# A change to a kernel

A Trainium2 kernel in raw Bass. Each change is traced through the code before it is run; then its result is given, and at the end why.

## The inputs

From the reference program:

~~~python
D_MODEL = 1024
BATCH = 1
SEQ = 512
DEPTH = 1
CHUNK = 64
Q_BLOCK = 128
ROPE_THETA = 500000.0
EPS = 1e-6
NEG = -1e30
MLA_HEADS = 8
MLA_Q_LORA = 384
MLA_KV_LORA = 256
MLA_NOPE = 64
MLA_ROPE = 32
MLA_V = 64
DSA_HEADS = 8
DSA_HEAD_DIM = 64
DSA_ROT = DSA_HEAD_DIM // 4
IDX_HEADS = 8
IDX_DIM = 64
IDX_ROT = IDX_DIM // 4
DSA_TOPK_MAX = 256
N_GROUPS = 8
EXPERTS_PER_GROUP = 4
N_EXPERTS = N_GROUPS * EXPERTS_PER_GROUP
EXPERT_FF = 256
TOPK_IN_GROUP = 2
IN_SIZES = (
    MLA_Q_LORA,
    MLA_KV_LORA,
    MLA_ROPE,
    DSA_HEADS * DSA_HEAD_DIM,
    DSA_HEADS * DSA_HEAD_DIM,
    DSA_HEADS * DSA_HEAD_DIM,
    IDX_HEADS * IDX_DIM,
    IDX_DIM,
    IDX_HEADS,
    D_MODEL,
    D_MODEL,
)
IN_WIDTH = sum(IN_SIZES)
N_META = 16
CONV_WIDTH = D_MODEL
CONV_KERNEL = 31
RWKV_HEAD = 64
RWKV_HEADS = D_MODEL // RWKV_HEAD
RWKV_WIDTH = RWKV_HEADS * RWKV_HEAD
DECAY_LORA = 64
ICLR_LORA = 64
GATE_LORA = 160
D_FF = 2816
FFN_KERNEL = 3
ALPHA = (2.0 * DEPTH) ** 0.25
def setup_inputs(seed=0):
    out = dict(first_inputs(seed))
    for name, value in second_inputs(seed + 1).items():
        if name != "x":
            out[name + "_2"] = value
    return out
def setup_inputs(seed=0):
    import zlib
    import numpy as np
    out = dict(_drawn_inputs(seed))
    spreads = {}
    factors = {'mla_q_norm_g': 2.944, 'b_router_group': 2.857, 'b_router_expert': 3.609}
    for name, (base, spread) in spreads.items():
        noise = np.random.default_rng([zlib.crc32(name.encode()), seed]).standard_normal(out[name].shape)
        drawn = base * np.exp(spread * noise) if base else spread * noise
        out[name] = __import__('jax').numpy.asarray(drawn.astype(out[name].dtype))
    for name, factor in factors.items():
        out[name] = (out[name] * factor).astype(out[name].dtype)
    return out
~~~

## The kernel

This version passes the check below. Parts that the changes do not touch are left out, as marked.

~~~python
from contextlib import ExitStack
import numpy as np
import concourse.bass as bass
from concourse import mybir
F32 = mybir.dt.float32
F32R = mybir.dt.float32r
ALU = mybir.AluOpType
ACT = mybir.ActivationFunctionType
AX = mybir.AxisListType.X
P = 128
D = 1024
KD = D // P
T1 = 512
META = 16
T2 = T1 + META
T3 = T1 + 4
O3 = T2 - T3
RING = 4
# ... lines 19 to 22 left out
HEADS = 8
NOPE, ROPE_D = 64, 32
HD = 64
# ... lines 26 to 33 left out
CH = 64
SLAB_COUNTS = [
# ... lines 36 to 51 left out
PARAM_COLS = [
    ("norm_mix_g", 8), ("mla_q_norm_g", 3), ("mla_kv_norm_g", 2), ("norm_ffn_g", 8), ("final_norm_g", 8),
# ... lines 54 to 60 stand in the diff
    PCOL[_name] = _n
    _n += _c
N_PARAMS = _n
CONST0 = [("ident", P), ("mean1024", P), ("ones64", P), ("mean64", P), ("eps", 4)]
# ... lines 65 to 77 left out
EPS_RMS, EPS_LN, EPS_GN = 0, 1, 2
# ... lines 79 to 95 left out
        half = rot // 2
# ... lines 97 to 116 left out
    c2 = np.zeros((P, N2), f)
# ... lines 118 to 129 left out
    full = np.zeros((kt * P, nt, P), w.dtype)
# ... lines 131 to 142 left out
def lay_out(a):
# ... lines 144 to 176 left out
    slabs = np.concatenate([s[name] for name, _ in SLAB_COUNTS])
# ... lines 178 to 183 left out
    cols = {n: col(a[n]) for n in ("norm_mix_g", "mla_q_norm_g", "mla_kv_norm_g", "norm_ffn_g", "final_norm_g")}
    for n in ("ln_in_g", "ln_in_b", "b_gate", "conv_dw_b", "conv_ln_g", "conv_ln_b", "w0", "a0", "k_k", "k_a",
              "r_k", "lnx_g", "lnx_b", "ln1_g", "ln1_b", "ln2_g", "ln2_b"):
        cols[n] = col(a[n + "_2"])
    cols["mu"] = col(mu)
    cols["conv_dw"] = a["conv_dw_2"][0].reshape(TAPS, 8, P).transpose(2, 1, 0).reshape(P, -1)
# ... lines 190 to 196 stand in the diff
    c0, c1, c2 = shape_constants()
    return {
        "x_t": np.ascontiguousarray(a["x"][0].reshape(T1, 8, P).transpose(2, 1, 0)),
# ... lines 200 to 211 stand in the diff
        first_sems = []
        def sem(name, first=None):
            count[0] += 1
            if first is None:
                return top.enter_context(nc.semaphore(name))
            first_sems.append(nc.alloc_semaphore(name=name))
            return first_sems[-1]
        def sbt(ctx, name, shape, dt=F32):
            return ctx.enter_context(nc.sbuf_tensor(name, shape, dt))
        def block():
            return nc.Block(no_gpsimd_drain=True)
# ... lines 223 to 226 left out
        moe_d = nc.dram_tensor("moe_rows", [T1 + P, D], F32, kind="Internal").ap()
        acc = [top.enter_context(nc.psum_tensor(f"acc{j}", [P, 2, 512], F32)) for j in range(4)]
        ring = [sbt(top, f"ring{j}", [P, 1024]) for j in range(RING)]
        par = sbt(top, "par", [P, N_PARAMS])
# ... lines 231 to 234 left out
        def link(e, eng, ins):
            c = chains[e]
            c[1] += 1
            ins.then_inc(c[0], 1)
            eng.wait_ge(c[0], c[1])
        def k0(name, n=P, at=0):
            return c0[:, C0[name] + at:C0[name] + at + n]
        def pcol(name, k, rows=P):
            return par[0:rows, PCOL[name] + k:PCOL[name] + k + 1]
        def A(j, t, rows=P, r0=0):
            n = len(halves(t))
            return acc[j][r0:r0 + rows, 0:n, 0:t // n]
# ... lines 247 to 252 left out
        def load_slabs(sp, name=None):
# ... lines 254 to 267 left out
        hi_made, lo_made = sem("slab_hi_made"), sem("slab_lo_made")
        x_hi, x_lo, x_count = sem("x_hi_made"), sem("x_lo_made"), [0]
        x_scaled, x_full, fin_count = sem("x_scaled"), sem("x_full"), [0]
        split_rank = {}
# ... lines 272 to 275 left out
        def slab_range(*names):
            table = dict(SLAB_COUNTS)
            return [SLAB0[m] + i for m in names for i in range(table[m])]
        class Weights:
# ... lines 280 to 288 left out
            def act(self, act, n):
# ... lines 290 to 295 left out
                if n - self.depth >= self.first:
                    act.wait_ge(*freed_by[n - self.depth])
                nc.scalar.activation(self.hi[n % self.depth][:, :], ring[n % RING][:, :], ACT.Copy).then_inc(hi_made, 1)
            def pool(self, pool, n):
                if self.next_low is not None and n < self.next_low:
                    return
# ... lines 302 to 307 stand in the diff
                self.act(act, n)
# ... lines 309 to 317 left out
            def all_pool(self, pool, names):
                for n in slab_range(*names):
                    self.pool(pool, n)
                pool.wait_ge(lo_made, split_rank[n] + 1)
            def wait(self, pe, n):
                pe.wait_ge(lo_made, split_rank[n] + 1)
                return self.hi[n % self.depth], self.lo[n % self.depth]
        class Operand:
# ... lines 326 to 329 left out
            def start(self, x, finish=None):
                self.x, self.base, self.finish = x, x_count[0], finish
                x_count[0] += self.kt
                if finish:
                    self.fin = fin_count[0]
                    fin_count[0] += self.kt
            def act(self, act, first=0, end=None):
                for k in range(first, end or self.kt):
# ... lines 338 to 340 left out
                    scaling, func, gain, bias = self.finish
# ... lines 342 to 348 left out
            def low(self, dve, k):
                dve.wait_ge(x_hi, self.base + k + 1)
                if self.finish:
                    dve.wait_ge(x_full, self.fin + k + 1)
                nc.vector.tensor_tensor(self.lo[:, k, :], self.x(k), self.hi[:, k, :].bitcast(F32),
                                        ALU.subtract).then_inc(x_lo, 1)
# ... lines 355 to 420 left out
        def normalize(tag, src, dst, kt, t, mean, gain, bias=None, eps=EPS_RMS, func=None, sent=None, left=None, enter=None, split=None):
# ... lines 422 to 427 left out
            with ExitStack() as ctx:
# ... lines 429 to 431 left out
                with block() as b:
                    if enter:
                        @b.sync
                        def _(sp):
                            enter[0](sp)
# ... lines 437 to 454 left out
                        def _(pool):
                            for n in split[0].ahead(split[1]):
                                split[0].pool(pool, n)
                    @b.scalar
                    def _(act):
# ... lines 460 to 472 left out
                        nc.scalar.activation(fold(std[:, :], t), A(1, t), ACT.Sqrt,
                                             bias=k0("eps", 1, eps)).then_inc(rooted, 1)
                        if centre and not left:
                            for k in range(kt):
                                wait(act, scaled, k + 1)
                                ins = nc.scalar.activation(dst(k), dst(k), func or ACT.Identity, scale=gain(k),
                                                           bias=bias(k))
# ... lines 480 to 482 left out
                    def _(dve):
# ... lines 484 to 492 left out
                        elif centre:
                            wait(dve, centred, kt)
                            wait(dve, squared, kt)
                            for k in range(kt):
                                nc.vector.tensor_tensor(dst(k), dst(k), rstd[:, :], ALU.mult).then_inc(scaled, 1)
                        else:
                            for k in range(kt):
                                nc.vector.scalar_tensor_tensor(out=dst(k), in0=src(k), scalar=gain(k),
                                                               in1=rstd[:, :], op0=ALU.mult, op1=ALU.mult)
                    if sent:
                        @b.sync
                        def _(sp):
                            done, stored, to = sent
                            for k in range(kt):
# ... lines 507 to 515 stand in the diff
                    return c1[:, C1[name] + at:C1[name] + at + n]
                h = sbt(c1x, "h", [P, KD, T1])
                c0_here = sem("c0_here", True)
                x_here = [sem(f"x_here{k}", True) for k in range(KD)]
                def load(sp):
                    sp.dma_start(c0[:, :], const0).then_inc(c0_here, 16)
                    for k in range(KD):
                        sp.dma_start(xt[:, k, :], x_t[:, k, :]).then_inc(x_here[k], 16)
                    sp.dma_start(par[:, :], params_d).then_inc(loaded, 16)
                    load_slabs(sp)
                    sp.dma_start(c1[:, :], const1).then_inc(c1_here, 16)
                    sp.wait_ge(loaded, 16)
# ... lines 528 to 532 left out
                with ExitStack() as mix:
                    mix_rstd = sbt(mix, "mix_rstd", [P, T1])
                    normalize("mix", lambda k: xt[:, k, :], lambda k: h[:, k, :], KD, T1, k0("mean1024"),
                              None, left=mix_rstd, enter=(load, arrived))
# ... lines 537 to 609 stand in the diff
            vb = sbt(att, "vb", [P, 4, 512])
            wi = sbt(att, "wi", [P, 4, HEADS])
# ... lines 612 to 616 left out
            def rotated(dve, swapped, sined, cosed, roped, i, x, kind, prod):
# ... lines 618 to 620 left out
                nc.vector.tensor_tensor(prod[i % 2][0:rows, :], prod[i % 2][0:rows, :],
                                        k1("sin96" if kind else "sin64", T1)[0:rows, :], ALU.mult).then_inc(sined, 1)
                nc.vector.tensor_tensor(x, x, k1("cos96" if kind else "cos64", T1)[0:rows, :], ALU.mult).then_inc(cosed, 1)
                dve.wait_ge(sined, i + 1)
                dve.wait_ge(cosed, i + 1)
                nc.vector.tensor_tensor(x, x, prod[i % 2][0:rows, :], ALU.add).then_inc(roped, 1)
# ... lines 627 to 631 left out
            with ExitStack() as px:
                hx = Operand(px, "in", KD, T1)
# ... lines 634 to 729 left out
                    def _(pool):
                        w.all_pool(pool, in_names + ["v_b"])
                    @b.sync
                    def _(sp):
                        load_slabs(sp, "v_b")
# ... lines 735 to 800 left out
                    def _(pool):
                        w.all_pool(pool, g_names)
                    @b.sync
                    def _(sp):
                        load_slabs(sp, "g_b")
# ... lines 806 to 836 left out
                def _(dve):
                    for i in range(8):
                        dve.wait_ge(up_out, i + 1)
                        rotated(dve, swapped, sined, cosed, roped, i, qa[0:96, i, :], 1, prod)
                @b.gpsimd
                def _(pool):
                    for hd in range(HEADS):
                        link("pool", pool, nc.gpsimd.tensor_copy(ka[64:96, hd, :], kr[64:96, :]))
                @b.sync
                def _(sp):
                    load_slabs(sp, "w_uv")
# ... lines 848 to 862 left out
                def _(pe):
                    pe_tiles(pe, w, "w_o_a", 4, KD, ax, T1, oy_ready, oy_out)
                    pe_tiles(pe, w, "w_o_b", 4, KD, bx, T1, oy_ready, oy_out, first=8)
                @b.scalar
                def _(act):
                    w.begin(act, ["w_o_a"], ax, bx)
                    w.all_act(act, ["w_o_a", "w_o_b"])
                    for n in w.ahead("w_out"):
                        w.act(act, n)
# ... lines 872 to 888 left out
                def _(pool):
                    w.all_pool(pool, ["w_o_a", "w_o_b"])
                    for n in w.ahead("w_out"):
                        w.pool(pool, n)
                @b.sync
                def _(sp):
                    load_slabs(sp, "w_o_b")
# ... lines 896 to 910 left out
                        nc.tensor.matmul(acc[1][64:96, 1, :], k0("mean1024", 32), sq[k % 4][:, :], start=(k == 0),
                                         stop=(k == KD - 1)).then_inc(tallied, 1)
# ... lines 913 to 929 left out
                def _(dve):
                    yx.dve(dve)
                    for i in range(8):
                        dve.wait_ge(xo_ready, i + 1)
                        nc.vector.tensor_tensor(xt[:, i, :], xt[:, i, :], acc[i % 4][:, 0, :],
                                                ALU.add).then_inc(xo_out, 1)
                @b.gpsimd
                def _(pool):
                    w.all_pool(pool, ["w_out"])
                @b.sync
                def _(sp):
                    load_slabs(sp, "w_out")
        attend_sems = [sem("att_" + n, True) for n in ("s_ready", "s_out", "probs", "scaled", "pt_ready", "pt_out", "o_ready", "o_out")]
        def attend(kinds, w):
            s_ready, s_out, probs, scaled, pt_ready, pt_out, o_ready, o_out = attend_sems
            pairs = [(kind, qt, i) for kind in kinds for qt in range(4) for i in range(HEADS // 2)]
            NP = len(pairs)
            two = range(2)
            with ExitStack() as ax, block() as b:
# ... lines 949 to 1004 left out
                    def normal(p):
                        for h_ in two:
                            dve.wait_ge(probs, 2 * p + h_ + 1)
                            link("dve", dve, nc.vector.reciprocal(one(ri, p, h_), one(rs, p, h_)))
                            nc.vector.tensor_scalar(scr(p, h_), scr(p, h_), one(ri, p, h_), None, ALU.mult).then_inc(scaled, 1)
# ... lines 1010 to 1015 left out
                def _(act):
                    def exps(p):
                        scale = pairs[p][0][4]
                        for h_ in two:
                            act.wait_ge(s_out, 2 * p + h_ + 1)
                            link("act", act, nc.scalar.activation(one(nm, p, h_), one(mx, p, h_), ACT.Copy, scale=-scale))
                            nc.scalar.activation(scr(p, h_), scr(p, h_), ACT.Exp, bias=one(nm, p, h_),
                                                 scale=scale, accum_out=one(rs, p, h_)).then_inc(probs, 1)
# ... lines 1024 to 1029 left out
                    def store(p):
                        o, qt, i = pairs[p][0][5], pairs[p][1], pairs[p][2]
                        for h_ in two:
                            act.wait_ge(o_ready, 2 * p + 2)
                            nc.scalar.activation(o[64 * h_:64 * h_ + 64, i, qt * P:(qt + 1) * P], obank(p, h_),
                                                 ACT.Copy).then_inc(o_out, 1)
# ... lines 1036 to 1046 left out
                    act.wait_ge(o_out, 2 * NP)
                @b.gpsimd
# ... lines 1049 to 1058 stand in the diff
                df, e1 = sbt(rx, "rt_df", [P, 4, 8]), sbt(rx, "rt_e1", [P, 4, 8])
# ... lines 1060 to 1065 left out
                rstd, dummy = sbt(rx, "rt_rstd", [P, 4]), sbt(rx, "rt_dummy", [P, 2])
                cleared, lgt_made, lg_turned = sem("rt_cleared", True), sem("rt_lgt_made", True), sem("rt_lg_turned", True)
                rooted, inverted = sem("rt_rooted", True), sem("rt_inverted", True)
# ... lines 1069 to 1072 left out
                def _(sp):
                    sp.dma_start(rb[:, :], router_bias.to_broadcast([P, 40])).then_inc(biased, 16)
                    for t in range(4):
                        sp.wait_ge(parted, 2 * t + 2)
                        sp.dma_start(tok_d[t * P:(t + 1) * P, :], h_tok[:, t, :]).then_inc(kept, 16)
                    sp.dma_start(tok_d[T1:T1 + P, :], h_tok[:, 3, :]).then_inc(kept, 16)
                    sp.wait_ge(kept, 80)
                @b.gpsimd
                def _(pool):
                    nc.gpsimd.memset(lgt[:, :], 0.0).then_inc(cleared, 1)
                    pool.wait_ge(cleared, 1)
                @b.tensor
                def _(pe):
                    pe.wait_ge(lgt_made, 2)
                    for tok in range(4):
                        mm = nc.tensor.transpose(by_token[:, tok, :], lgt[:, tok * P:(tok + 1) * P], k0("ident")[0:96, 0:96])
                    mm.then_inc(lg_turned, 1)
                    for i in range(8):
                        if i >= 4:
                            pe.wait_ge(parted, i - 3)
                        tok, half = i // 2, i % 2
                        for q in range(4):
                            mm = nc.tensor.transpose(acc[i % 4][:, 0, q * P:(q + 1) * P],
                                                     h[:, 4 * half + q, tok * P:(tok + 1) * P], k0("ident"))
                        mm.then_inc(turned, 1)
                    pe.wait_ge(hot_made, 1)
                    for tok in range(4):
                        for t in range(tok + 1):
                            nc.tensor.matmul(acc[3][:, 1, 8 * tok:8 * tok + 8], k1("before" if t == tok else "ones"),
                                             hot[:, t, :], start=(t == 0), stop=(t == tok))
# ... lines 1103 to 1108 stand in the diff
                    L = lambda ins: link("dve", dve, ins)
                    dve.wait_ge(cleared, 1)
                    v.tensor_copy(lgt[64:96, :], acc[1][64:96, 1, :]).then_inc(lgt_made, 1)
                    dve.wait_ge(rooted, 1)
                    v.reciprocal(rstd[:, :], rstd[:, :]).then_inc(inverted, 1)
# ... lines 1114 to 1120 left out
                    def first_best(x, top, n, rev, tmp, best, signal=None):
# ... lines 1122 to 1125 left out
                        ins = v.tensor_tensor(best, tmp, bc(9, n), ALU.is_equal)
# ... lines 1127 to 1169 left out
                def _(act):
                    act.wait_ge(cleared, 1)
                    nc.scalar.activation(lgt[0:40, :], acc[0][0:40, 1, :], ACT.Copy).then_inc(lgt_made, 1)
                    nc.scalar.activation(dummy[:, 0:1], k0("eps", 1, EPS_RMS), ACT.Sqrt)
                    act.wait_ge(lg_turned, 1)
                    nc.scalar.activation(rstd[:, :], by_token[:, :, 64], ACT.Sqrt, bias=k0("eps", 1, EPS_RMS)).then_inc(rooted, 1)
                    nc.scalar.activation(dummy[:, 1:2], k0("eps", 1, EPS_RMS), ACT.Exp)
                    act.wait_ge(inverted, 1)
                    for i in range(8):
# ... lines 1179 to 1193 stand in the diff
            slab_here = [sem(f"moe_in{j}", True) for j in range(RAW)]
            w_hi, w_lo, w_used = sem("moe_w_hi", True), [sem("moe_w_lo_even", True), sem("moe_w_lo_odd", True)], sem("moe_w_used", True)
            onehot, listed, index_made, index_kept = sem("onehot_made", True), sem("slots_listed", True), sem("index_made", True), sem("index_kept", True)
            unused_found, fetched, x_turned, put_back = sem("unused_found", True), sem("rows_fetched", True), sem("rows_turned", True), sem("rows_back", True)
# ... lines 1198 to 1203 left out
            with ExitStack() as ex, block() as b:
# ... lines 1205 to 1256 left out
                            mm = nc.tensor.transpose(bank(5 + k // 4)[:, k % 4 * P:k % 4 * P + P], rows[:, k * P:(k + 1) * P], k0("ident"))
# ... lines 1258 to 1279 left out
                                mm = nc.tensor.transpose(bank(4)[:, f * P:(f + 1) * P], hid[e % 2][:, f * P:(f + 1) * P], k0("ident"))
# ... lines 1281 to 1437 left out
                def _(pool):
# ... lines 1439 to 1442 left out
                    def body(n, g):
# ... lines 1444 to 1446 left out
                        pool.wait_ge(x_turned, n * 2 + 2)
# ... lines 1448 to 1451 left out
                        nc.gpsimd.indirect_dma_start(moe_d, bass.IndirectOffsetOnAxis(ap=index_y[:, 0:1], axis=0), ys[:, :], None).then_inc(put_back, 16)
                        pool.wait_ge(put_back, n * 16 + 16)
                        pool.sem_inc(y_free, 1)
# ... lines 1455 to 1485 stand in the diff
            with ExitStack() as rx:
                mixers(rx, pool_of_h, h, k2, wa)
            ffn(h, r_at)
        def mixers(rx, pool_of_h, h, k2, wa):
# ... lines 1490 to 1495 left out
            wx = ExitStack()
            with ExitStack() as cx:
# ... lines 1498 to 1500 left out
                glu_ready, glu_sig, glu_out = sem("glu_ready"), sem("glu_sig"), sem("glu_out")
# ... lines 1502 to 1517 stand in the diff
                                return
# ... lines 1519 to 1521 left out
                            nc.scalar.activation(fold(sg[i % 2][:, :], T2), A(2 * i % 4 + 1, T2),
                                                 ACT.Sigmoid).then_inc(glu_sig, 1)
# ... lines 1524 to 1530 stand in the diff
                            nc.vector.tensor_tensor(fold(cp[:, i, TAPS - 1:], T2), fold(sg[i % 2][:, :], T2),
# ... lines 1532 to 1537 stand in the diff
                        load_slabs(sp, "conv_in")
                y1 = lambda q: cp[:, q, 0:T2]
# ... lines 1540 to 1544 left out
                N_MIX = len(rw_dest)
                SLOTS = 2
                csum = lambda q: A(2 + q % 2, T2)
                with ExitStack() as tx, block() as b:
# ... lines 1549 to 1552 left out
                    def _(pe):
                        i = 0
                        for name, n in rw_names:
                            pe_tiles(pe, w, name, KD, n, hx, T2, rw_ready, rw_out, first=i, slots=SLOTS)
                            i += n
                    @b.scalar
                    def _(act):
                        act.wait_ge(zeroed, 4)
                        def take(i):
                            act.wait_ge(rw_ready, i + 1)
                            if i >= N_MIX:
                                act.wait_ge(conv_done, i - N_MIX + 1)
                                act.wait_ge(rw_out, i)
                                nc.scalar.activation(fold(y1(i - N_MIX), T2), A(i % SLOTS, T2), ACT.Sigmoid,
                                                     bias=pcol("b_gate", i - N_MIX)).then_inc(rw_out, 1)
# ... lines 1568 to 1574 left out
                    def _(pool):
                        nc.gpsimd.tensor_scalar(keep[:, :], par[:, o_mu:o_mu + 27], -1.0, 1.0, ALU.mult,
                                                ALU.add).then_inc(zeroed, 1)
                        for i in range(3):
                            nc.gpsimd.memset(sh[i][:, 0:1], 0.0).then_inc(zeroed, 1)
                        w.all_pool(pool, [name for name, n in rw_names])
# ... lines 1581 to 1667 left out
                    def over(j, mat, x, rows=P, start=True, stop=True):
                        for s, (lo, hi) in enumerate(halves(T2)):
                            mm = nc.tensor.matmul(acc[j][0:rows, s, 0:hi - lo], mat, x[:, lo:hi], start=start, stop=stop)
                        return mm
# ... lines 1672 to 1798 left out
                    nc.gpsimd.tensor_copy(own[:, :, :], k0("ident")[0:16, 0:16].unsqueeze(2).to_broadcast([16, 16, 64])).then_inc(owned, 1)
# ... lines 1800 to 1825 left out
        def recurrence(r, k, v, kk, a, o, wc, k2, kk_r):
# ... lines 1827 to 1831 left out
            DIAG = 16
# ... lines 1833 to 1836 left out
            X_, M_, MT_, BACK = 0, 2, 4, 6
            pe_did, act_did, dve_did, pool_did = sem("rec_pe"), sem("rec_act"), sem("rec_dve"), sem("rec_pool")
            TM_A, TM_B, TM_K, TM_V = range(4)
# ... lines 1840 to 1930 left out
            with ExitStack() as nx, block() as b:
# ... lines 1932 to 1935 left out
                X = unit("X")
# ... lines 1937 to 1955 left out
                JOINT = (X_, BACK)
                OUT = (BACK + 1, BACK)
                KEYED = (X_, M_)
# ... lines 1959 to 2481 left out
                    def over(j, mat, x, rows=P, start=True, stop=True):
                        for s, (lo, hi) in enumerate(halves(T3)):
                            mm = nc.tensor.matmul(acc[j][0:rows, s, 0:hi - lo], mat, x[:, lo:hi], start=start, stop=stop)
                        return mm
# ... lines 2486 to 2569 left out
                    nc.gpsimd.tensor_copy(own[:, :, :], k0("ident")[0:16, 0:16].unsqueeze(2).to_broadcast([16, 16, 64])).then_inc(owned, 1)
# ... lines 2571 to 2578 left out
                def _(sp):
                    h_back = sem("gn_h_back")
                    sp.dma_start(h[:, :, :], h_d).then_inc(h_back, 16)
                    load_slabs(sp, "g_up")
                    sp.wait_ge(h_back, 16)
# ... lines 2584 to 2596 left out
                def _(sp):
                    sp.dma_start(y[:, :, :], y_d).then_inc(back, 16)
                    for name in names:
                        load_slabs(sp, name)
                    sp.wait_ge(back, 16)
                @b.tensor
                def _(pe):
                    pe_tiles(pe, w, "gate_b", KD, 8, hx, T3, g_ready, g_out)
                    pe_tiles(pe, w, "rw_out", KD, 8, ox, T3, o_ready, o_out, prior=(g_out, 8))
                    pe_tiles(pe, w, "w_o2", KD, 8, yx, T3, w_ready, w_out, prior=(o_out, 8))
# ... lines 2607 to 2647 left out
        def ffn(h, free_at):
            up_ready, up_read, tapped, silued, hid_made = (sem("ff_" + n) for n in ("up_ready", "up_read", "tapped", "silued", "hid"))
            dn_ready, dn_out, stored = sem("ff_dn_ready"), sem("ff_dn_out"), sem("out_stored")
            with ExitStack() as fx:
# ... lines 2652 to 2666 left out
                    def _(pe):
                        pe_tiles(pe, w, "ffn_up", KD, 2 * NF, hx, T3, up_ready, up_read)
# ... lines 2669 to 2720 left out
                    def _(sp):
                        load_slabs(sp, "ffn_up")
                wux.close()
                with ExitStack() as dx, block() as b:
# ... lines 2725 to 2728 left out
                    def _(pe):
                        pe_tiles(pe, w, "ffn_down", NF, 8, ux, T1, dn_ready, dn_out)
# ... lines 2731 to 2741 left out
                    def _(dve):
                        ux.dve(dve)
                        for i in range(8):
                            dve.wait_ge(dn_ready, i + 1)
                            nc.vector.scalar_tensor_tensor(out=h[:, i, META:], in0=h[:, i, META:], scalar=ALPHA,
                                                           in1=acc[i % 4][:, 0, :], op0=ALU.mult, op1=ALU.add).then_inc(dn_out, 1)
                    @b.gpsimd
                    def _(pool):
                        w.all_pool(pool, ["ffn_down"])
                    @b.sync
                    def _(sp):
                        load_slabs(sp, "ffn_down")
            ht = lambda q: h[:, q, META:]
            normalize("ln2", ht, ht, KD, T1, k0("mean1024"), lambda q: pcol("ln2_g", q), lambda q: pcol("ln2_b", q), EPS_LN,
                      sent=(sem("out_made"), stored, out))
# ... lines 2757 to 2768 stand in the diff
    import concourse.bacc as _bacc
# ... lines 2770 to 2779 left out
~~~

## The check

Each version is built for the chip and then run in the instruction-level simulator with its race detector on. The run must end, and the outputs must be finite and agree with the reference within bounds. A version can fail by a data race, a semaphore race, a deadlock, NaN or inf, wrong values, a read of memory that it has not written, or a refusal by the build. The simulator fills memory that was never written with NaN and refuses most reads of bytes that still belong to an earlier tile.

## Change 1, to the kernel above

~~~diff
--- before.py
+++ after.py
@@ -54,7 +54,7 @@
     ("ln_in_g", 8), ("ln_in_b", 8), ("b_gate", 16), ("conv_dw", 8 * TAPS), ("conv_dw_b", 8),
     ("conv_ln_g", 8), ("conv_ln_b", 8), ("mu", 27), ("w0", 8), ("a0", 8), ("k_k", 8), ("k_a", 8),
     ("r_k", 8), ("lnx_g", 8), ("lnx_b", 8), ("ln1_g", 8), ("ln1_b", 8), ("ffn_dw", 3 * 2 * NF),
-    ("ln2_g", 8), ("ln2_b", 8), ("router", 8 * 40), ("meta", 8 * META),
+    ("ln2_g", 8), ("ln2_b", 8), ("router", 8 * 40),
 ]
 PCOL, _n = {}, 0
 for _name, _c in PARAM_COLS:
@@ -190,7 +190,6 @@
     cols["ffn_dw"] = a["ffn_dw_2"][0].reshape(3, 2 * NF, P).transpose(2, 1, 0).reshape(P, -1)
     r = np.concatenate([a["w_router_group"][0], a["w_router_expert"][0]], 1)
     cols["router"] = r.reshape(8, P, 40).transpose(1, 0, 2).reshape(P, -1)
-    cols["meta"] = a["meta_tokens_2"].reshape(META, 8, P).transpose(2, 1, 0).reshape(P, -1)
     for name, n in PARAM_COLS:
         assert cols[name].shape == (P, n), (name, cols[name].shape)
     params = np.concatenate([cols[name] for name, _ in PARAM_COLS], 1)
@@ -200,12 +199,13 @@
         "slabs": slabs, "moe_slabs": moe, "params": np.ascontiguousarray(params),
         "router_bias": np.concatenate([a["b_router_group"][0], a["b_router_expert"][0]])[None],
         "const0": c0, "const1": c1, "const2": c2,
+        "meta_rows": a["meta_tokens_2"], "final_row": a["final_norm_g"][None],
     }
 def halves(t):
     return [(0, t)] if t <= 512 else [(0, t // 2), (t // 2, t)]
 def fold(ap, t):
     return ap.rearrange("p (h w) -> p h w", h=len(halves(t)))
-def program(nc, x_t, slabs, moe_slabs, params_d, router_bias, const0, const1, const2, out):
+def program(nc, x_t, slabs, moe_slabs, params_d, router_bias, const0, const1, const2, meta_rows, final_row, out):
     top = ExitStack()
     with top:
         count = [0]
@@ -302,6 +302,11 @@
                 self.next_low = n + 1
                 pool.wait_ge(hi_made, split_rank[n] + 1)
                 nc.gpsimd.tensor_tensor(self.lo[n % self.depth][:, :], ring[n % RING][:, :],
+                                        self.hi[n % self.depth][:, :].bitcast(F32), ALU.subtract).then_inc(lo_made, 1)
+            def dve(self, dve, n):
+                self.next_low = n + 1
+                dve.wait_ge(hi_made, split_rank[n] + 1)
+                nc.vector.tensor_tensor(self.lo[n % self.depth][:, :], ring[n % RING][:, :],
                                         self.hi[n % self.depth][:, :].bitcast(F32), ALU.subtract).then_inc(lo_made, 1)
             def begin(self, act, names, *operands):
                 n = slab_range(*names)[0]
@@ -507,9 +512,9 @@
                                 sp.wait_ge(done, k + 1)
                                 sp.dma_start(to[:, k, :], dst(k)).then_inc(stored, 16)
                             sp.wait_ge(stored, 16 * kt)
-        loaded = sem("inputs_loaded")
+        loaded, h_turned = sem("inputs_loaded"), sem("h_turned")
         v_back = sem("v_back")
-        def first_block(xt):
+        def first_block(first, xt):
             with ExitStack() as c1x:
                 c1 = sbt(c1x, "c1", [P, N1])
                 def k1(name, n=P, at=0):
@@ -537,73 +542,109 @@
                     with ExitStack() as att:
                         w_out = attention_part(att, mix, xt, h, k1, mix_rstd, c1_here)
                     out_projection(xt, h, w_out)
+                x1 = first.enter_context(nc.sbuf_tensor("x1_tok", [P, 4, D], F32, side="right"))
                 with ExitStack() as mx:
-                    experts(mx, xt, h, k1)
-        def enter_second(xt, h, c2, root):
-            const2_in = sem("const2_in")
-            scaled, x_sq, x_summed, meaned, centred = (sem("ent_" + n) for n in ("scaled", "x_sq", "x_summed", "meaned", "centred"))
-            y_sq, y_summed, eased, under, rooted = (sem("ent_" + n) for n in ("y_sq", "y_summed", "eased", "under", "rooted"))
+                    experts(mx, xt, x1, h, k1)
+            return x1
+        def enter_second(x1, h, c2, turned):
+            const2_in, meta_in, gain_in = sem("const2_in"), sem("ent_meta_in"), sem("ent_gain_in")
+            came = [sem(f"ent_rows_in{t}") for t in range(4)]
+            added, gained, squared, centred, eased, rooted, normed = (sem("ent_" + n) for n in (
+                "added", "gained", "squared", "centred", "eased", "rooted", "normed"))
+            m_squared, m_centred, m_rooted, m_normed, m_turned, m_out = (sem("ent_meta_" + n) for n in (
+                "squared", "centred", "rooted", "normed", "turned", "out"))
+            bank = lambda i: acc[i // 2][:, i % 2, :]
             with ExitStack() as ex, block() as b:
-                sqx = [sbt(ex, f"ent_sqx{i}", [P, T1]) for i in range(4)]
-                sqy = [sbt(ex, f"ent_sqy{i}", [P, T2]) for i in range(4)]
-                ease = sbt(ex, "ent_ease", [P, T2])
+                x = [sbt(ex, f"ent_x{t}", [P, D]) for t in range(4)]
+                xm, gain = sbt(ex, "ent_meta", [META, D]), sbt(ex, "ent_gain", [P, D])
+                spare, spare_m = [sbt(ex, f"ent_spare{i}", [P, D]) for i in range(2)], sbt(ex, "ent_spare_meta", [META, D])
+                total, minus, sq, var, ease, root = (sbt(ex, "ent_" + n, [P, 4]) for n in ("total", "minus", "sq", "var", "ease", "root"))
+                of_meta, dummy = sbt(ex, "ent_of_meta", [META, 4]), sbt(ex, "ent_dummy", [P, 1])
                 EPS_OF_LN, EPS_OF_RMS = 1e-5, 1e-6
+                one = lambda y, t: y[:, t:t + 1]
                 @b.sync
                 def _(sp):
+                    sp.dma_start(xm[:, :], meta_rows).then_inc(meta_in, 16)
+                    sp.dma_start(gain[:, :], final_row.to_broadcast([P, D])).then_inc(gain_in, 16)
+                    for t in range(4):
+                        sp.dma_start(x[t][:, :], moe_d[t * P:(t + 1) * P, :]).then_inc(came[t], 16)
                     sp.dma_start(c2[:, :], const2).then_inc(const2_in, 16)
+                    for t in range(4):
+                        sp.wait_ge(came[t], 16)
                     sp.wait_ge(const2_in, 16)
                 @b.gpsimd
                 def _(pool):
                     nc.clear_and_free_semaphores(first_sems)
-                    o = PCOL["meta"]
-                    nc.gpsimd.tensor_copy(h[:, :, 0:META], par[:, o:o + 8 * META].rearrange("p (k t) -> p k t", k=8)).then_inc(scaled, 1)
-                    nc.gpsimd.memset(ease[:, 0:META], EPS_OF_LN).then_inc(eased, 1)
                 @b.tensor
                 def _(pe):
-                    def over(j, x, k, t):
-                        for s, (lo, hi) in enumerate(halves(t)):
-                            mm = nc.tensor.matmul(acc[j][:, s, 0:hi - lo], k0("mean1024"), x[:, lo:hi], start=(k == 0), stop=(k == 7))
-                        return mm
+                    pe.wait_ge(m_normed, 1)
                     for k in range(KD):
-                        pe.wait_ge(scaled, k + 2)
-                        mm = over(0, h[:, k, :], k, T2)
-                    mm.then_inc(meaned, 1)
-                    for k in range(KD):
-                        pe.wait_ge(x_sq, k + 1)
-                        over(2, sqx[k % 4], k, T1).then_inc(x_summed, 1)
-                    for k in range(KD):
-                        pe.wait_ge(y_sq, k + 1)
-                        over(1, sqy[k % 4], k, T2).then_inc(y_summed, 1)
+                        mm = nc.tensor.transpose(bank(7)[:, META * k:META * k + META], xm[:, k * P:(k + 1) * P],
+                                                 k0("ident")[0:META, 0:META])
+                    mm.then_inc(m_turned, 1)
+                    for t in range(4):
+                        pe.wait_ge(normed, t + 1)
+                        for k in range(KD):
+                            if t == 0 and k == 7:
+                                pe.wait_ge(m_out, KD)
+                            mm = nc.tensor.transpose(bank(k)[:, t * P:(t + 1) * P], x[t][:, k * P:(k + 1) * P], k0("ident"))
+                            if t == 3:
+                                mm.then_inc(turned, 1)
                 @b.scalar
                 def _(act):
-                    act.wait_ge(scaled, 1)
+                    nc.scalar.activation(dummy[:, :], k0("eps", 1, EPS_RMS), ACT.Sqrt)
+                    act.wait_ge(m_centred, 1)
+                    nc.scalar.activation(spare_m[:, :], xm[:, :], ACT.Square, bias=of_meta[:, 1:2], accum_out=of_meta[:, 2:3]).then_inc(m_squared, 1)
+                    act.wait_ge(m_squared, 1)
+                    nc.scalar.activation(of_meta[:, 3:4], of_meta[:, 2:3], ACT.Sqrt, scale=1.0 / D,
+                                         bias=k0("eps", 1, EPS_LN)[0:META, :]).then_inc(m_rooted, 1)
+                    act.wait_ge(m_turned, 1)
                     for k in range(KD):
-                        nc.scalar.activation(h[:, k, META:T2], xt[:, k, :], ACT.Copy, scale=pcol("final_norm_g", k)).then_inc(scaled, 1)
-                    for k in range(4):
-                        nc.scalar.activation(sqx[k][:, :], xt[:, k, :], ACT.Square).then_inc(x_sq, 1)
-                    for k in range(KD):
-                        act.wait_ge(centred, k + 1)
-                        if k >= 4:
-                            act.wait_ge(y_summed, k - 3)
-                        nc.scalar.activation(sqy[k % 4][:, :], h[:, k, :], ACT.Square).then_inc(y_sq, 1)
-                        if k < 4:
-                            act.wait_ge(x_summed, k + 1)
-                            nc.scalar.activation(sqx[k][:, :], xt[:, k + 4, :], ACT.Square).then_inc(x_sq, 1)
-                    act.wait_ge(under, 1)
-                    nc.scalar.activation(root[:, :], root[:, :], ACT.Sqrt).then_inc(rooted, 1)
+                        nc.scalar.activation(h[:, k, 0:META], bank(7)[:, META * k:META * k + META], ACT.Identity,
+                                             scale=pcol("ln_in_g", k), bias=pcol("ln_in_b", k)).then_inc(m_out, 1)
+                    def rooted_variance(t):
+                        act.wait_ge(eased, t + 1)
+                        act.wait_ge(centred, t + 1)
+                        nc.scalar.activation(one(root, t), one(var, t), ACT.Sqrt, scale=1.0 / D, bias=one(ease, t)).then_inc(rooted, 1)
+                    for t in range(4):
+                        act.wait_ge(added, t + 1)
+                        if t:
+                            act.wait_ge(squared, t)
+                        nc.scalar.activation(spare[0][:, :], x[t][:, :], ACT.Square, accum_out=one(sq, t)).then_inc(squared, 1)
+                        if t:
+                            rooted_variance(t - 1)
+                        act.wait_ge(gained, t + 1)
+                        nc.scalar.activation(spare[1][:, :], x[t][:, :], ACT.Square, bias=one(minus, t), accum_out=one(var, t)).then_inc(centred, 1)
+                    rooted_variance(3)
                 @b.vector
                 def _(dve):
-                    tt = nc.vector.tensor_tensor
-                    dve.wait_ge(meaned, 1)
-                    for k in range(KD):
-                        tt(fold(h[:, k, :], T2), fold(h[:, k, :], T2), A(0, T2), ALU.subtract).then_inc(centred, 1)
-                    dve.wait_ge(x_summed, 8)
-                    nc.vector.tensor_scalar(ease[:, META:T2], acc[2][:, 0, :], EPS_OF_RMS, EPS_OF_LN, ALU.add, ALU.mult).then_inc(eased, 1)
-                    dve.wait_ge(eased, 2)
-                    dve.wait_ge(y_summed, 8)
-                    tt(fold(root[:, :], T2), A(1, T2), fold(ease[:, :], T2), ALU.add).then_inc(under, 1)
-                    dve.wait_ge(rooted, 1)
-                    link("dve", dve, nc.vector.reciprocal(root[:, :], root[:, :]))
+                    v = nc.vector
+                    L = lambda ins: link("dve", dve, ins)
+                    dve.wait_ge(meta_in, 16)
+                    L(v.tensor_reduce(of_meta[:, 0:1], xm[:, :], AX, ALU.add))
+                    v.tensor_scalar(of_meta[:, 1:2], of_meta[:, 0:1], -1.0 / D, None, ALU.mult).then_inc(m_centred, 1)
+                    dve.wait_ge(m_rooted, 1)
+                    L(v.reciprocal(of_meta[:, 3:4], of_meta[:, 3:4]))
+                    dve.wait_ge(m_centred, 1)
+                    v.tensor_scalar(xm[:, :], xm[:, :], of_meta[:, 1:2], of_meta[:, 3:4], ALU.add, ALU.mult).then_inc(m_normed, 1)
+                    dve.wait_ge(gain_in, 16)
+                    def scaled(t):
+                        dve.wait_ge(came[t], 16)
+                        v.tensor_tensor(x[t][:, :], x[t][:, :], x1[:, t, :], ALU.add).then_inc(added, 1)
+                        dve.wait_ge(squared, t + 1)
+                        L(v.tensor_tensor_reduce(x[t][:, :], x[t][:, :], gain[:, :], 1.0, 0.0, ALU.mult, ALU.add, one(total, t)))
+                        v.tensor_scalar(one(minus, t), one(total, t), -1.0 / D, None, ALU.mult).then_inc(gained, 1)
+                        v.tensor_scalar(one(ease, t), one(sq, t), EPS_OF_LN / D, EPS_OF_LN * EPS_OF_RMS, ALU.mult, ALU.add).then_inc(eased, 1)
+                    def normal(t):
+                        dve.wait_ge(rooted, t + 1)
+                        L(v.reciprocal(one(root, t), one(root, t)))
+                        dve.wait_ge(gained, t + 1)
+                        v.tensor_scalar(x[t][:, :], x[t][:, :], one(minus, t), one(root, t), ALU.add, ALU.mult).then_inc(normed, 1)
+                    for t in range(4):
+                        scaled(t)
+                        if t:
+                            normal(t - 1)
+                    normal(3)
         def attention_part(att, mix, xt, h, k1, mix_rstd, c1_here):
             qb, kb = sbt(att, "qb", [P, 4, T1]), sbt(att, "kb", [P, 4, T1])
             qi, ki = sbt(att, "qi", [P, 4, T1]), sbt(att, "ki", [P, T1])
@@ -1049,10 +1090,11 @@
                 def _(pool):
                     for n in w.ahead("w_o_a"):
                         w.pool(pool, n)
-        def route(h, k1, h_tok, comb, rank, passes):
+        def route(xt, x1, h, k1, h_tok, comb, rank, passes):
             biased, hot_made, ranked = sem("rt_biased", True), sem("rt_hot", True), sem("rt_ranked", True)
             shifted, exped, paired, exped2 = sem("rt_shifted", True), sem("rt_exped", True), sem("rt_paired", True), sem("rt_exped2", True)
             turned, parted, kept = sem("rt_turned", True), sem("rt_parted", True), sem("rt_rows_kept", True)
+            x_turned, x_parted = sem("rt_x_turned", True), sem("rt_x_parted", True)
             with ExitStack() as rx, block() as b:
                 rb = sbt(rx, "rt_bias", [P, 40])
                 lg = sbt(rx, "rt_lg", [P, 4, 40])
@@ -1103,6 +1145,16 @@
                     for t in range(4):
                         mm = nc.tensor.matmul(acc[3][:, 1, 32:40], k1("ones"), hot[:, t, :], start=(t == 0), stop=(t == 3))
                     mm.then_inc(ranked, 1)
+                    for i in range(8):
+                        if i < 4:
+                            pe.wait_ge(parted, i + 5)
+                        else:
+                            pe.wait_ge(x_parted, i - 3)
+                        tok, half = i // 2, i % 2
+                        for q in range(4):
+                            mm = nc.tensor.transpose(acc[i % 4][:, 0, q * P:(q + 1) * P],
+                                                     xt[:, 4 * half + q, tok * P:(tok + 1) * P], k0("ident"))
+                        mm.then_inc(x_turned, 1)
                 @b.vector
                 def _(dve):
                     v = nc.vector
@@ -1179,15 +1231,20 @@
                         act.wait_ge(turned, i + 1)
                         nc.scalar.activation(h_tok[:, i // 2, i % 2 * 512:i % 2 * 512 + 512], acc[i % 4][:, 0, :],
                                              ACT.Copy, scale=rstd[:, i // 2:i // 2 + 1]).then_inc(parted, 1)
+                    def x_rows(i):
+                        act.wait_ge(x_turned, i + 1)
+                        nc.scalar.activation(x1[:, i // 2, i % 2 * 512:i % 2 * 512 + 512], acc[i % 4][:, 0, :], ACT.Copy).then_inc(x_parted, 1)
                     act.wait_ge(shifted, 1)
                     nc.scalar.activation(e1[:, :, :], df[:, :, :], ACT.Exp).then_inc(exped, 1)
                     act.wait_ge(paired, 1)
                     nc.scalar.activation(small[:, 5, :], small[:, 3, :], ACT.Exp).then_inc(exped2, 1)
-        def experts(mx, xt, h, k1):
+                    for i in range(8):
+                        x_rows(i)
+        def experts(mx, xt, x1, h, k1):
             comb, rank = sbt(mx, "comb", [P, 4, GROUPS + 1, 5]), sbt(mx, "rank", [P, 4, GROUPS + 2])
             passes = mx.enter_context(nc.sbuf_tensor("passes", [P, 1], mybir.dt.int32))
             with ExitStack() as tx:
-                route(h, k1, sbt(tx, "h_tok", [P, 4, D]), comb, rank, passes)
+                route(xt, x1, h, k1, sbt(tx, "h_tok", [P, 4, D]), comb, rank, passes)
             PER = len(MOE_ORDER)
             AHEAD, RAW = MOE_AHEAD, MOE_RAW
             number = {key: u for u, key in enumerate(MOE_ORDER)}
@@ -1455,31 +1512,6 @@
                     pool.sem_inc(y_free, 1)
                     fetch(0)
                     groups(pool, body)
-            m_turned, m_added = sem("moe_turned", True), sem("moe_added", True)
-            with ExitStack() as ex, block() as b:
-                mt = [sbt(ex, f"moe_tok{t}", [P, D]) for t in range(4)]
-                came = [sem(f"moe_rows_in{t}", True) for t in range(4)]
-                @b.sync
-                def _(sp):
-                    for t in range(4):
-                        sp.dma_start(mt[t][:, :], moe_d[t * P:(t + 1) * P, :]).then_inc(came[t], 16)
-                    for t in range(4):
-                        sp.wait_ge(came[t], 16)
-                @b.tensor
-                def _(pe):
-                    for t in range(4):
-                        pe.wait_ge(came[t], 16)
-                    for k in range(KD):
-                        if k >= 4:
-                            pe.wait_ge(m_added, k - 3)
-                        for t in range(4):
-                            mm = nc.tensor.transpose(bank(k % 4)[:, t * P:(t + 1) * P], mt[t][:, k * P:(k + 1) * P], k0("ident"))
-                        mm.then_inc(m_turned, 1)
-                @b.vector
-                def _(dve):
-                    for k in range(KD):
-                        dve.wait_ge(m_turned, k + 1)
-                        nc.vector.tensor_tensor(xt[:, k, :], xt[:, k, :], bank(k % 4), ALU.add).then_inc(m_added, 1)
         def second_block(pool_of_h, r_at, h, c2, wa):
             def k2(name, n=CH, at=0):
                 return c2[:, C2[name] + at:C2[name] + at + n]
@@ -1502,16 +1534,32 @@
                 px = cx.enter_context(ExitStack())
                 hx = Operand(px, "h", KD, T2)
                 w = Weights(px, "h", 3)
-                hx.start(lambda q: h[:, q, :], (lambda q: nc.vector.tensor_tensor(h[:, q, :], h[:, q, :], wa[:, :], ALU.mult),
-                                                ACT.Identity, lambda q: pcol("ln_in_g", q), lambda q: pcol("ln_in_b", q)))
+                hx.start(lambda q: h[:, q, :])
+                from_turned = lambda q: acc[q // 2][:, q % 2, :]
+                first_slabs = slab_range("conv_in")[:2]
+                meta_hi, full_made = sem("h_meta_hi"), [sem("h_full_even"), sem("h_full_odd")]
                 with ExitStack() as gx, block() as b:
                     sg = [sbt(gx, f"glu_sg{i}", [P, T2]) for i in range(2)]
                     @b.tensor
                     def _(pe):
+                        pe.wait_ge(x_lo, hx.base + 2)
                         pe_tiles(pe, w, "conv_in", KD, 16, hx, T2, glu_ready, glu_out)
                     @b.scalar
                     def _(act):
-                        w.begin(act, ["conv_in"], hx)
+                        def round_turned(q):
+                            act.wait_ge(h_turned, q + 1)
+                            nc.scalar.activation(hx.hi[:, q, META:], from_turned(q), ACT.Identity, scale=pcol("ln_in_g", q),
+                                                 bias=pcol("ln_in_b", q)).then_inc(x_hi, 1)
+                            if q % 2:
+                                nc.scalar.activation(h[:, q, META:], from_turned(q), ACT.Identity, scale=pcol("ln_in_g", q),
+                                                     bias=pcol("ln_in_b", q)).then_inc(full_made[1], 1)
+                        w.act(act, first_slabs[0])
+                        nc.scalar.activation(hx.hi[:, :, 0:META], h[:, :, 0:META], ACT.Copy).then_inc(meta_hi, 1)
+                        for q in range(4):
+                            round_turned(q)
+                        w.act(act, first_slabs[1])
+                        for q in range(4, KD):
+                            round_turned(q)
                         def take(t):
                             i = t // 2
                             if t % 2 == 0:
@@ -1524,7 +1572,19 @@
                         tile_loop(act, w, [("conv_in", KD, 16)], take)
                     @b.vector
                     def _(dve):
-                        hx.dve(dve)
+                        def full(q):
+                            dve.wait_ge(x_hi, hx.base + q + 1)
+                            nc.vector.tensor_scalar(h[:, q, META:], from_turned(q), pcol("ln_in_g", q), pcol("ln_in_b", q),
+                                                    ALU.mult, ALU.add).then_inc(full_made[0], 1)
+                        w.dve(dve, first_slabs[0])
+                        dve.wait_ge(meta_hi, 1)
+                        for q in range(KD):
+                            if q % 2 == 0:
+                                full(q)
+                            if q == 4:
+                                w.dve(dve, first_slabs[1])
+                            dve.wait_ge(full_made[q % 2], q // 2 + 1)
+                            hx.low(dve, q)
                         nc.vector.memset(cp[:, :, 0:TAPS - 1], 0.0)
                         for i in range(8):
                             dve.wait_ge(glu_sig, i + 1)
@@ -1532,6 +1592,7 @@
                                                     A(2 * i % 4, T2), ALU.mult).then_inc(glu_out, 2)
                     @b.gpsimd
                     def _(pool):
+                        pool.wait_ge(lo_made, split_rank[first_slabs[1]] + 1)
                         w.all_pool(pool, ["conv_in"])
                     @b.sync
                     def _(sp):
@@ -2757,12 +2818,12 @@
         with ExitStack() as second:
             with ExitStack() as first:
                 xt = first.enter_context(nc.sbuf_tensor("xt", [P, KD, T1], F32, side="right"))
-                first_block(xt)
+                x1 = first_block(first, xt)
                 x2r_at = -(-nc.sbuf_base // 32) * 32
                 x2r, c2 = sbt(second, "x2r", [P, 2, KD, T2]), sbt(second, "c2", [P, N2])
                 x2 = x2r[:, 0, :, :]
                 wa = sbt(second, "wa", [P, T2])
-                enter_second(xt, x2, c2, wa)
+                enter_second(x1, x2, c2, h_turned)
             second_block(x2r, x2r_at + 4 * KD * T2, x2, c2, wa)
 def kernel(**inputs):
     import numpy as _np
~~~

### Trace

1. Hunks in order.
 - PARAM_COLS and `cols` lose "meta", 128 columns. New DRAM inputs `meta_rows` [16,1024] and `final_row` [1,1024].
 - `Weights.dve` is a DVE form of the low part; it increments `lo_made`.
 - `h_turned` is a lasting semaphore. `x1_tok` [P,4,D] is 16 KiB on the right side.
 - `enter_second` is rewritten token-major: banks 0 to 7 are acc[k//2][:,k%2,:], with many new semaphores.
 - `route` gains eight groups of four transposes of `xt` into acc[i%4][:,0,:], copied to `x1`.
 - `experts` drops its final block, which added the MoE rows into `xt`.
 - `conv_in` reads the turned PSUM banks directly, and `hx.hi` and `h` are written from them. DVE makes two low slabs.

2. Route, PE side. For i=0 the wait is `parted` >= 5, meaning ACT has finished h_tok copy 4, which read acc[0]. The h loop's last user of acc[0] is i=4, so count 5 is right. i=3 waits for 8, freeing acc[3]. i=4 waits `x_parted` >= 1, and i=7 waits 4, each the prior user of its bank. `x_rows(i)` waits `x_turned` >= i+1. These close the slot order.

3. Could the new transposes collide with another engine in acc[j][:,0,:]? The rank matmuls use acc[3][:,1,...], the odd bank, and are earlier on PE. DVE reads ranks there; the x transposes use bank 0 of each pair. The definition of `by_token` lies in a left-out line. The h transposes used the same four banks in the same block with `by_token` live for ACT's and DVE's reads, so an overlap would already exist. `lg_turned` precedes them in both versions, so the place of `by_token` is apart from those banks.

4. Does x1 get complete visibility? The ACT copies increment `x_parted` to 8, but only 4 is waited on. The block end joins the engines; the race detector's view of the last four copies rests on that join. The original's `parted` values 5 to 8 were waited by sp (`2*t+2`). Other blocks end with un-waited last writes: `m_added` 8 in the removed block, and `normalize`'s final scalar_tensor_tensor has no increment. The first reader of x1 is two blocks later. This closes on that printed pattern.

5. Lifetime of x1 and xt. `first` holds both on the right side, and `first.enter_context` comes before `experts`. `x1_tok` is allocated while c1 and h are live on the left. Space in `experts`: the removed block had 16 KiB of mt, but the expert loop itself keeps many left-out buffers, so that sum cannot be formed. Could the xt right slot be released out of order? `first` pops x1 then xt, in stack order. The mixing blocks are over when x1 is created.

6. Space in `enter_second`. Right: xt 16384 + x1 16384. Left: c0, par, ring 4*4096 = 16384, x2r 2*8*528*4 = 33792, wa 2112, c2. Inner: x 4*4096 = 16384, xm 4096, gain 4096, spare 8192, spare_m 4096, so about 36.9 KB. The old inner was 4*2048 + 4*2112 + 2112 = 18752. Growth with x1 is about 34.5 KB. N2 is not printed. The sum is about 128 KB plus par (about 1,500 columns, 6 KB), c0 2 KB and c2, under the limit unless c2 is very large.

7. `moe_d` reads. The removed block loaded the rows from the same DRAM tensor right after the expert block; the last scatter is waited `put_back`, then the block ends. The new sp loads come in the next block, so order is unchanged. DVE now waits `came[t]` itself. The sp loads `xm` and `gain` into freed left space after the block ended.

8. `clear_and_free_semaphores(first_sems)` runs on Pool at the start of `enter_second`. Does anything in this block use a first semaphore? The new ones `came`, `meta_in` and so on are made by `sem(name)` without `True`. They were allocated before the clear, so their numbers differ. The removed `m_turned` and `moe_rows_in` were first ones; the new `rt_x_turned` and `rt_x_parted` are cleared with the others. `link` uses `chains`, made earlier. Total semaphore count: three old names go as locals with new ones around 22 against 12. Enter semaphores live in `top` beyond this, and the later totals are left out; the first group drops 6 and gains 2.

9. Meta chain. DVE reduces xm into of_meta[:,0], linked; -1/D gives minus mean, then `m_centred`. ACT waits it, squares with the bias into spare_m, accumulating the centred square sum in column 2, then Sqrt(sum/D + eps). DVE takes the reciprocal, linked, and normalises in place. DVE's in-place write of xm follows ACT's read through `m_squared`, then `m_rooted`. The first ACT instruction writes `dummy` only; nothing else touches it. PE waits `m_normed` and turns [16,128] pieces to [128,16] in bank 7 at columns 16k, eight in 128 columns. Identity [0:16,0:16] is legal.

10. Bank 7 sharing. ACT reads bank 7 after `m_turned`, and PE must not write it meanwhile. At t=0, k=7 there is `m_out` >= 8. The t=0 pieces k=0 to 6 use banks 0 to 6. This closes.

11. Does final norm then layer norm hold algebraically? x is the row sum; y = x*g*r with r = 1/sqrt(mean(x²)+1e-6). LN(y) = (xg - mean(xg)) / sqrt(var(xg) + 1e-5/r²). `ease` = sq*1e-5/D + 1e-11 = 1e-5*(mean x² + 1e-6). `var` divided by D via scale, bias ease. Correct. `final_norm_g` columns remain in `par`.

12. Token loop. `scaled(t)`: DVE adds, ACT squares x (waits `added` t+1), and DVE waits `squared` t+1 before overwriting. ACT then waits `gained` t+1 and squares with minus. For t=0, DVE next runs scaled(1) and then normal(0), which waits `rooted` 1. ACT at t=1: waits added 2, `squared` 1, squares, then `rooted_variance(0)`. DVE in scaled(1) waits `squared` 2, which ACT gives before rooted_variance(0), so no cycle. rooted_variance(0) needs `eased` 1, already given. ACT then waits `gained` 2, given in scaled(1). Last: rooted_variance(3), normal(3).

13. WAW on spare[1]: centred(t) for t=1 follows rooted_variance(0), which waits `centred` 1. spare[0] waits `squared` t. Neither repeats without a wait. In normal(t) the DVE write of x[t] follows ACT's centred read through `rooted`. The in-place `root` reciprocal is linked. `tensor_scalar` for ease reads `sq`, ordered by `squared`; its `minus` read in normal waits `gained`. `minus` was read by ACT through `gained`, and total through L.

14. `tensor_tensor_reduce` with out equal to in0 and arguments (out, in0, in1, scale, scalar, op0, op1, accum). Is this instruction available on DVE under this signature? The Trainium skill does not say, and its name is in no printed line of the passing code. Two SBUF inputs at partition 0 and an accumulator output are ordinary. The in-place form advances elementwise at equal addresses. No printed line refuses it.

15. PE's turned banks. For t=0..3, piece k goes to columns t*P of bank k; each is a complete transpose of its own, so clearing written bits harms no data. `turned` increments only at t=3, eight in order, and MATMULs complete in program order, so `h_turned` >= q+1 covers all four token pieces of bank q. `h_turned` is used once, starting from 0. The next block waits it again, beyond the join.

16. `conv_in` PSUM reads. ACT reads bank q for hi (and odd-q h), while DVE reads bank q for even q. DVE `full(q)` waits `x_hi` >= base+q+1, so ACT's read of bank q has ended. For odd q only ACT reads. ACT goes on to q+1, a different bank. No collision by bank.

17. PE against these banks. `pe_tiles` writes acc[0], then others. PE waits `x_lo` >= base+2 first. Tile 0 is A(0,T2), banks 0 and 1. x_lo base+2 means hx.low(1) done, after full(0) and `full_made[1]` >= 1: ACT finished both reads of bank 1 and DVE its read of bank 0. Tile 1 goes to acc[1], banks 2 and 3, which are read for q=2,3. Does PE reach tile 1 before q=3 is consumed? Tile 0 needs all eight k operands, and the matmul for k=7 waits x_lo for k=7, in program order, unless `pe_tiles` interleaves tiles. That body is left out; with tile-major order, all banks are free by then. The explicit guard for acc[0] alone agrees with tile-major order.

18. Does the x_lo guard rest on cross-engine visibility? `hx.low(q)` for even q waits `full_made[0]` >= q//2+1, own engine, giving RAW on h. For odd q it waits `full_made[1]`. low(q) reads hi[:,q,:] including META columns: DVE waited `meta_hi`. PE reads meta hi columns through x_lo, transitive from DVE's wait. h META columns were written in `enter_second`, joined.

19. Semaphore orders. `full_made` even is DVE only, odd ACT only; `x_hi` ACT only. `lo_made`: DVE increments for first_slabs[0] and [1], Pool later. Pool waits `split_rank[first_slabs[1]]+1` before any slab, so the two engines' increments do not interleave. Does Pool then skip the first two? `if self.next_low is not None and n < self.next_low: return`, with next_low set by dve to n+1 at build time; the vector block is traced before gpsimd, so Pool begins at slab 2. PE's low waits: lo_made counts to rank+1, ordered.

20. `next_low` might be tested by ACT or by `tile_loop` for hi. `w.act` is traced for first_slabs[0] and [1] before `tile_loop`; the left-out part of `act` holds its own skip, like `next_low`. In its printed lines `begin` did `n = slab_range(*names)[0]` and `self.act(act, n)`; the new code replaces it with the acts of both first slabs and the x work, and tile_loop then acts later slabs. The second slab done early: lines 288 to 294 decide whether a repeat returns. `ahead` and `all_act` both already re-visit slabs done ahead ("w_out" in `ahead`, then the later block), so a skip exists.

21. Does any hang arise among ACT, DVE, PE? ACT: slab 0 hi, meta, q 0..3, slab 1 hi, q 4..7. DVE: slab 0 low, q 0..3, full(4) waits x_hi 5, which needs ACT after slab 1 hi, then dve slab 1. Depth 3 and RING 4 hold slabs 0 and 1 without waiting on PE. Loads of these slabs come from earlier `load_slabs` progress. Ring reuse after slab low: sp waits for a slab's release by `lo_made` rank; the hi read is covered through the low.

22. DVE writes hx.lo, ACT writes hx.hi at META: as F32R from PSUM. `hx.hi[:, :, 0:META]` with a 3-D Copy is legal. `Operand.low` tests `self.finish`, now None, so `x_full` is not waited; `fin_count` stays consistent since start without finish adds nothing. x_hi at base+8 matches kt. Later users of `wa`: still passed on; enter_second no longer writes it (`turned` replaces `root`). Its former value was used only in the removed lambda; in `mixers` it may be scratch in left-out lines.

23. `h` after hx: later reads of h want the LN output, and both h halves now hold it. The old finish wrote it in place by the same gain and bias. DVE's memset on `cp` keeps its place.

24. Weighing: certain faults are absent in the printed lines. The riskiest new access is PE's first tile over banks 0 and 1, closed by `pe.wait_ge(x_lo, hx.base + 2)` with `full_made`. Residual doubt lies in `tensor_tensor_reduce`, space during the expert loop with 16 KiB more, and the tile order in `pe_tiles`. The forecast is a pass.

Verdict before the run: it passes the check (chance of passing: 69 in 100).

### Result

The version passed the check. It also gave the right result on a Trainium2 chip.

## Why change 1 passed

A near version failed with a data race:

~~~text
PsumBankConflict: PSUM bank conflict (core 0): DVE READ(acc0) and the earlier Activation READ(acc0) both use PSUM bank 0, partitions 0-31, and nothing orders them: the earlier instruction is Activation instruction #804 and engine DVE is only synchronized with Activation instructions through #803.
Prior Instruction I-7345 : ACT Activation wait:S[h_turned]>=1 out=[dt.float32r@h_xhi_set+16:[[4224, 128], [1, 512]]] in=[dt.float32@acc0_set:[[1024, 128], [1, 512]], dt.float32@par_set+37:[[900, 128], [1, 1]], dt.float32@par_set+29:[[900, 128], [1, 1]], 0] func=ActivationFunctionType.Identity  update:S[x_hi_made]++1
[cut]
~~~

From that version to this one:

~~~diff
--- before.py
+++ after.py
@@ -1574,5 +1574,5 @@
                     def _(dve):
                         def full(q):
-                            dve.wait_ge(h_turned, q + 1)
+                            dve.wait_ge(x_hi, hx.base + q + 1)
                             nc.vector.tensor_scalar(h[:, q, META:], from_turned(q), pcol("ln_in_g", q), pcol("ln_in_b", q),
                                                     ALU.mult, ALU.add).then_inc(full_made[0], 1)
@@ -1593,4 +1593,5 @@
                     @b.gpsimd
                     def _(pool):
+                        pool.wait_ge(lo_made, split_rank[first_slabs[1]] + 1)
                         w.all_pool(pool, ["conv_in"])
                     @b.sync
~~~

The weakest place is the pair of readers on one turned bank. For each even `q`, ACT's `round_turned(q)` reads `from_turned(q)` into `hx.hi`, and DVE's `full(q)` reads the same bank into `h`.

Both need `h_turned >= q + 1`, but that only orders each of them behind PE. What separates them is `dve.wait_ge(x_hi, hx.base + q + 1)`, because ACT's read carries `.then_inc(x_hi, 1)`. For odd `q` both reads are on ACT, so no DVE read of that turned data exists.

The near version had `dve.wait_ge(h_turned, q + 1)` there. Its message shows the result for `q = 0`: I-7345 is the ACT `Identity` that waits `S[h_turned]>=1`, reads acc0 and updates `S[x_hi_made]++`. DVE reads PSUM bank 0 while synchronized only through Activation instruction #803, and the ACT read is #804. The diff's other line, Pool's wait on `lo_made`, orders no PSUM read and has no part in this message.

The deciding rule is in the message and in the Trainium skill's PSUM page: two engines may not use one bank and quadrant at once, two reads included. The page reports `PSUM_COLLISION` and mostly wrong read data on trn2 for such a pair. The near version's chip behaviour is not run.

PE's later write is held by `pe.wait_ge(x_lo, hx.base + 2)`, which follows all the reads of banks 0 and 1.

The trace in hindsight. The forecast was right. Step 16 decided it, by naming the ACT and DVE reads of one bank and the `x_hi` wait. Step 24 ranked PE's first tile as riskier; that guard is sound too.

Step 6 is false in "about 1,500 columns, 6 KB": the message prints a `par` row of 900 elements, 3,600 bytes. Its "about 128 KB" is also too high: the parts it lists with sizes sum to 121,920 bytes. Step 8 is false in "around 22 against 12": `enter_second` makes 3 + 4 + 7 + 6 = 20 semaphores against 1 + 5 + 5 = 11.

Steps 3, 17, 20, 21 and 22 rested partly on left-out lines: the place of `by_token`, the order in `pe_tiles`, the skip in `act`, slab release and other uses of `wa`. The pass settles that the build accepts `tensor_tensor_reduce` and that space suffices; the chip run gave the right result.

To carry over. When a change lets two engines read the same PSUM bank and quadrant directly, check that one reader is ordered behind the other reader's completion, as by a wait on its increment; a shared wait on the producer does not order two reads.
